# A change to a kernel

A Trainium2 kernel in raw Bass for eight cores. Each change is traced through the code before it is run; then its result is given, and at the end why.

## The inputs

From the reference program:

~~~python
D_MODEL = 1024
BATCH = 4
SEQ = 8192
DEPTH = 1
MIX_WIDTH = D_MODEL
POOL_WIDTH = MIX_WIDTH // 2
POOL_WINDOWS = (2, 4, 8, 16)
N_POOL_GROUPS = len(POOL_WINDOWS)
POOL_GROUP_DIM = POOL_WIDTH // N_POOL_GROUPS
ATTN_WIDTH = MIX_WIDTH - POOL_WIDTH
HEAD_DIM = 64
N_HEADS = ATTN_WIDTH // HEAD_DIM
DILATED_PATTERNS = ((128, 1), (512, 4), (2048, 16))
BLOCK = 128
N_BUCKETS = 32
MAX_DISTANCE = 2048
D_FF = 4 * D_MODEL
NORM_EPS = 1e-6
NEG_INF = -1e30
def setup_inputs(seed: int = 0) -> dict:
    key = jax.random.key(seed)
    ks = jax.random.split(key, 12)
    f32 = jnp.float32
    nrm = lambda k, shape, scale: jax.random.normal(k, shape, f32) * scale
    return {
        "x": nrm(ks[0], (BATCH, SEQ, D_MODEL), 1.0),
        "mix_norm_g": 1.0 + nrm(ks[1], (D_MODEL,), 0.02),
        "w_in": nrm(ks[2], (D_MODEL, POOL_WIDTH + 3 * ATTN_WIDTH), D_MODEL ** -0.5),
        "pool_w": nrm(ks[3], (N_POOL_GROUPS, POOL_GROUP_DIM, POOL_GROUP_DIM), POOL_GROUP_DIM ** -0.5),
        "pool_scale": 1.0 + nrm(ks[4], (POOL_WIDTH,), 0.02),
        "q_norm_g": 1.0 + nrm(ks[5], (HEAD_DIM,), 0.02),
        "k_norm_g": 1.0 + nrm(ks[6], (HEAD_DIM,), 0.02),
        "rel_bias": nrm(ks[7], (N_BUCKETS, N_HEADS), 0.1),
        "w_out": nrm(ks[8], (MIX_WIDTH, D_MODEL), MIX_WIDTH ** -0.5),
        "mlp_norm_g": 1.0 + nrm(ks[9], (D_MODEL,), 0.02),
        "w_up": nrm(ks[10], (D_MODEL, D_FF), D_MODEL ** -0.5),
        "w_down": nrm(ks[11], (D_FF, D_MODEL), D_FF ** -0.5),
    }
~~~

## The kernel

This version passes the check below. Parts that the changes do not touch are left out, as marked.

~~~python
import math
import numpy as np
import concourse.bass as bass
import concourse.mybir as mybir
from concourse.bass_utils import run_bass_kernel_spmd
F32 = mybir.dt.float32
BF16 = mybir.dt.bfloat16
ALU = mybir.AluOpType
AF = mybir.ActivationFunctionType
NCORES = 8
D = 1024
SEQ = 8192
NOWN = 4096
CH = 2048
NCTX = 3 * CH
NBLK = NCTX // 512
DFF = 4096
EPS = 1e-6
NEG = -30000.0
DILS = (1, 4, 16)
POOLW = (2, 4, 8, 16)
NW = 14
def _bucket(n):
    if n < 16:
        return n
    d_f = np.float32(max(n, 1))
    val = np.log(d_f / np.float32(16)) / np.float32(math.log(2048 / 16)) * np.float32(16)
    return min(16 + int(np.int32(val)), 31)
# ... lines 29 to 44 left out
def _host_consts(half):
    oh, mk = _bias_consts()
    invc = np.zeros((128, 64), np.float32)
    for g, w in enumerate(POOLW):
        for r in range(4):
            for il in range(4):
                invc[:, g * 16 + r * 4 + il] = 1.0 / (min(4 * il + r + 1, w) if half == 0 else w)
    hv = np.full((128, 64), 1.0 if half == 1 else 0.0, np.float32)
    return dict(c_oh=oh, c_mk=mk, c_id=np.eye(128, dtype=np.float32), c_invc=invc, c_hv=hv)
class Plan:
    def __init__(self):
        self.steps = []
        self.total = {}
        self.n = {}
        self.banks = list(range(8))
        self.zs = []
        self.ev_end = {}
        self.open = set()
    def count(self, name):
        i = self.n.get(name, 0)
        self.n[name] = i + 1
        return i
    def bump(self, sem, by=1):
        v = self.total.get(sem, 0)
        self.total[sem] = v + by
        return v
    def bank(self, b=None):
        if b is None:
            b = next(x for x in self.banks if x not in self.open)
        self.banks.remove(b)
        self.banks.append(b)
        return b, self.bump("mb%d" % b)
    def add(self, kind, **k):
        k["kind"] = kind
        self.steps.append(k)
        return k
    def join(self, names):
        self.steps.append(dict(kind="JOIN", totals={n: self.total[n] for n in names if n in self.total}))
def x_load(P, b):
    if b:
        P.bump("x_ld%d" % (b % 3), 32)
    P.add("XL", b=b, free_mm=P.n.get("mm_end%d" % (b - 3), 0))
def x_square(P, b, s, eng):
    P.add("XQ", b=b, s=s, eng=eng, n=P.bump("x_sq_" + eng))
def x_sum(P, b, sq):
    bank, use = P.bank()
    P.bump("x_on")
    P.bump("x_rs")
    P.add("XO", b=b, bank=bank, use=use, sq=sq, free=P.ev_end.get(b - 2))
def x_column(P, b):
    P.bump("x_dg")
    P.bump("x_rt")
    P.add("XT", b=b)
def w_load(P, what):
    P.add("WL", what=what, mm=P.total.get("mm", 0))
def w_fold(P, what, kts):
    for kt in kts:
        P.add("WF", what=what, kt=kt, n=P.bump("ws_" + what))
def proj_group(P, pend, b, what, e):
    own = b >= 4
    bank, use = P.bank(e if b == 0 and what == "k" else None)
    mm = P.bump("mm")
    k = dict(b=b, what=what, e=e, bank=bank, use=use, mm=mm)
    P.ev_end[b] = (bank, use)
    if what in ("q", "k"):
        k.update(z=P.count("z"), zn=P.bump("z_mul_" + what), raw_free=P.zs[-4] if len(P.zs) >= 4 else None)
        P.zs.append((what, k["zn"]))
    elif what == "u":
        if own and e == 0:
            P.bump("u_carry")
    P.add("G", **k)
    if what in ("q", "k"):
        pend.append([1, lambda: square_qk(P, k)])
        pend.append([3, lambda: finish_qk(P, k)])
    elif what == "v" and e == 3:
        P.bump("vst", 16)
        uses = [(s["bank"], s["use"]) for s in P.steps if s["kind"] == "G" and s["b"] == b and s["what"] == "v"]
        P.add("VS", b=b, uses=uses)
    elif what == "u" and e == 3 and own:
        uses = [(s["bank"], s["use"]) for s in P.steps if s["kind"] == "G" and s["b"] == b and s["what"] == "u"]
        pend.append([1, lambda: window_a(P, b, 0, uses)])
        pend.append([2, lambda: window_b(P, b, 0, 0)])
        pend.append([2, lambda: window_b(P, b, 0, 1)])
        for g in range(2):
            pend.append([3 + g, lambda g=g: pool_out(P, b, g)])
            pend.append([4 + g, lambda g=g: pool_mix(P, b, g)])
        pend.append([4, lambda: window_a(P, b, 1, uses)])
        for o in range(4):
            pend.append([5 + o, lambda o=o: window_b(P, b, 1, o)])
        for g in range(2, 4):
            pend.append([7 + g, lambda g=g: pool_out(P, b, g)])
            pend.append([8 + g, lambda g=g: pool_mix(P, b, g)])
def square_qk(P, k):
    P.bump("z_sq")
    P.add("ZQ", z=k["z"], bank=k["bank"], use=k["use"])
def finish_qk(P, k):
    z = k["z"]
    bank, use = P.bank()
    P.bump("k_bones")
    P.bump("k_rs")
    P.bump("zst%d" % (z % 5), 16)
    P.add("ZB", z=z, zn=k["zn"], bank=bank, use=use, what=k["what"], e=k["e"], b=k["b"], rs_free=P.zs[z - 2] if z >= 2 else None)
def window_a(P, b, half, uses):
    P.add("WA", b=b, half=half, uses=uses, at=P.bump("w_a", 2), free_wb=P.total.get("w_b", 0), free_up=P.total.get("u_pool", 0))
def window_b(P, b, half, o):
    P.add("WB", b=b, half=half, o=o, at=P.bump("w_b"), w_a=P.total["w_a"], free_up=P.total.get("u_pool", 0))
def pool_out(P, b, g):
    edge = b == 4
    k = dict(b=b, g=g, edge=edge, i=P.bump("u_pool"), w_a=P.total["w_a"], w_b=P.total["w_b"])
    if edge:
        k["edge_n"] = P.bump("u_edge", 2)
    P.add("UP", **k)
def pool_mix(P, b, g):
    bank, use = P.bank()
    i = P.bump("u_mm")
    P.bump("ust%d" % (i % 2), 16)
    P.add("UM", b=b, g=g, i=i, bank=bank, use=use)
def tick(pend):
    for d in pend:
        d[0] -= 1
    while True:
        due = [d for d in pend if d[0] <= 0]
        if not due:
            return
        d = due[0]
        pend.remove(d)
        d[1]()
OWN_ORDER = "u0 q0 u1 u2 q1 u3 v0 q2 v1 q3 v2 k0 v3 k1 k2 k3".split()
HALO_ORDER = "k0 v0 k1 v1 k2 v2 k3 v3".split()
LAST_ORDER = "q0 k0 v0 q1 k1 v1 q2 k2 v2 q3 k3 v3 u0 u1 u2 u3".split()
FIRST_ORDER = "k0 k1 k2 k3 v0 v1 v2 v3".split()
def block_thunks(P, pend, b, sq_next):
    order = LAST_ORDER if b >= 10 else OWN_ORDER if b >= 4 else (["u0", "u1", "u2", "u3"] if b == 3 else []) + (HALO_ORDER if b else FIRST_ORDER)
    n = len(order)
    at = {}
    def put(frac, f):
        at.setdefault(min(n - 1, int(n * frac)), []).append(f)
    if b + 2 < NBLK and b:
        put(0, lambda: x_load(P, b + 2))
    if b == 0:
        put(0.4, lambda: w_fold(P, "v", range(8)))
    if b in (1, 2):
        what = "uq"[b - 1]
        put(0, lambda: w_load(P, what))
        for s in range(4):
            put(0.55 + 0.12 * s, lambda s=s: w_fold(P, what, (2 * s, 2 * s + 1)))
    if b + 1 < NBLK:
        for s in range(4):
            put(0.25 + 0.1 * s, lambda s=s: x_square(P, b + 1, s, sq_next))
        put(0.75, lambda: x_sum(P, b + 1, sq_next))
        put(0.9, lambda: x_column(P, b + 1))
    def thunk(i):
        proj_group(P, pend, b, order[i][0], int(order[i][1]))
        for f in at.get(i, ()):
            f()
        tick(pend)
        if i == n - 1:
            P.n["mm_end%d" % b] = P.total["mm"]
    return [lambda i=i: thunk(i) for i in range(n)]
def table_first(P):
    uses = [P.bank() for _ in range(3)]
    P.bump("f_mm", 3)
    P.bump("fd_st", 16)
    P.add("TF", uses=uses)
def table_load(P, pw):
    P.bump("hk_ld%d" % pw, 16)
    P.add("TH", pw=pw)
def table_exp(P, pw, hg):
    P.bump("t_exp")
    P.add("TM", pw=pw, hg=hg)
def convert(P):
    i = P.count("conv")
    P.bump("conv_o" if i < 2 else "conv_u" if i < 10 else "conv_d%d" % (i - 10), 16)
    P.add("CONV", i=i)
def unit_list():
    units = [(2, -1, [(2 * i, 0), (2 * i + 1, 0)]) for i in range(8)]
    for g in range(4):
        units += [(0, g, [(0, 4 * g), (0, 4 * g + 1)]), (0, g, [(0, 4 * g + 2), (0, 4 * g + 3)])]
        units += [(1, g, [(0, g), (1, g)]), (1, g, [(2, g), (3, g)])]
    return units
UNITS = unit_list()
def pair_loads(P, c, j):
    pi = (c - 1) * 4 + j
    kl_free = (pi - 1) * 48 if pi >= 2 else 0
    out = [(kl_free, "KL", dict(c=c, j=j, slot=pi % 2, use=pi // 2, free=kl_free))]
    for hh in range(2):
        H = 2 * pi + hh
        fr = 24 * (H - 1) if pi else 0
        out.append((fr, "QL", dict(c=c, j=j, hh=hh, free=fr)))
    first = (pi - 1) * 48 + 24
    out.append((first + 8 if pi else 0, "VL2", dict(c=c, j=j, use=pi, free=first + 8 if pi else 0)))
    for g in range(-1, 4):
        fr = first + 8 + 4 * (min(g + 1, 3) + 1)
        out.append((fr if pi else 0, "VL1", dict(c=c, j=j, g=g, use=pi, free=fr if pi else 0)))
    return out
def emit_load(P, kind, k):
    if kind == "KL":
        P.bump("kl%d" % k["slot"], 16)
        k["stores"] = {n: P.total[n] for n in ("zst0", "zst1", "zst2", "zst3", "zst4")}
    elif kind == "QL":
        P.bump("ql%d" % k["hh"], 16)
        k["stores"] = {n: P.total[n] for n in ("zst0", "zst1", "zst2", "zst3", "zst4")}
    elif kind == "VL2":
        P.bump("vl2", 32)
        k["stores"] = {"vst": P.total["vst"]}
    else:
        P.bump("vl1_%d" % (k["g"] + 1), 32)
        k["stores"] = {"vst": P.total["vst"]}
    P.add(kind, **k)
PROJ_SEMS = ("x_ld0 x_ld1 x_ld2 x_sq_act x_sq_pool x_on x_rs x_dg x_rt mm u_carry u_pool u_edge u_mm ust0 ust1 w_a w_b "
             "z_sq k_bones k_rs z_mul_q z_mul_k zst0 zst1 zst2 zst3 zst4 vst").split()
def attention(P, pend, loads, fill, conv_at):
    n = 2 * 8 * 24
    fill = list(fill)
    for idx in range(0, n + 2, 2):
        for i in ((idx, idx + 1) if idx < n else ()):
            H, s = i // 24, i % 24
            p, g, blocks = UNITS[s]
            c, j, hh = 1 + H // 8, (H % 8) // 2, H % 2
            bank = 2 + i % 2
            use = P.bump("mb%d" % bank)
            P.bump("sc")
            P.bump("p_mul")
            P.add("S", c=c, i=i, H=H, s=s, p=p, blocks=blocks, j=j, hh=hh, bank=bank, use=use)
        while fill and fill[0][0] <= idx + 1:
            fill.pop(0)[1]()
        if idx in conv_at:
            convert(P)
        tick(pend)
        tick(pend)
        for i in ((idx - 2, idx - 1) if idx >= 2 else ()):
            H, s = i // 24, i % 24
            p, g, blocks = UNITS[s]
            c, j, hh = 1 + H // 8, (H % 8) // 2, H % 2
            P.bump("pv")
            P.add("PV", c=c, i=i, H=H, s=s, p=p, blocks=blocks, j=j, hh=hh,
                  sums=None if i else [P.total["mb%d" % b] for b in range(4, 8)])
            if s >= 8 and s % 4 == 3:
                on = P.bump("o_ln")
                P.bump("o_cp")
                P.add("ON", H=H, hh=hh, g=g, i=i, on=on, pair=H // 2)
                if hh:
                    def ex(H=H, j=j, c=c, g=g, on=on):
                        y = P.bump("o_ex")
                        P.bump("y_mul")
                        P.bump("yst%d" % (y % 2), 16)
                        P.add("OY", pair=H // 2, j=j, c=c, g=g, y=y, on=on)
                    pend.append([2, ex])
            for ld in [x for x in loads if x[0] <= i + 1 and (x[2]["c"] == 1 or P.n.get("kv_end"))]:
                loads.remove(ld)
                emit_load(P, ld[1], ld[2])
    while pend:
        tick(pend)
    assert not fill
def spread(fill, start, end):
    return [(start + int((end - start) * i / len(fill)), f) for i, f in enumerate(fill)]
def mlp_items():
    items = [("o", 0, m, 0) for m in range(8)] + [("n", 0, 0, 0)] + [("-", 0, 0, 0)] * 8
    for B in range(8):
        items += [("u", B, f, 0) for f in range(32)]
        for gi in range(32):
            items.append(("d", B, gi // 4, gi % 4))
            if B < 7:
                if gi < 16 and gi % 2 == 0:
                    items.append(("o", B + 1, gi // 2, 0))
                if gi == 20:
                    items.append(("n", B + 1, 0, 0))
    return items
ITEMS = mlp_items()
TILES = [it for it in ITEMS if it[0] in "oud"]
TILE_AT = {it: w for w, it in enumerate(TILES)}
def load_weight(P):
    w = P.count("lw")
    if w < len(TILES):
        P.bump("wr%d" % (w % NW), 16)
        P.add("LW", wt=w, tile=TILES[w])
def first_weights(P):
    for _ in range(NW):
        load_weight(P)
def load_mix(P, B):
    P.bump("mix_ld", 16)
    P.add("LM", B=B, stores={n: P.total[n] for n in ("ust0", "ust1", "yst0", "yst1")},
          free=TILE_AT[("o", B - 1, 7, 0)] + 1 if B else 0)
def load_resid(P, B):
    P.bump("xr_ld%d" % (B % 2), 16)
    P.add("XR", B=B)
def mlp_item(P, it):
    what, B, m, q = it
    if what == "-":
        return
    if what == "n":
        bank, use = P.bank()
        P.bump("c_on")
        P.bump("c_rs")
        P.bump("c_nm", 8)
        P.add("CN", B=B, bank=bank, use=use)
        return
    w = TILE_AT[it]
    P.bump("wc")
    if what == "o":
        bank, use = P.bank()
        P.bump("c_sq")
        P.add("CO", B=B, m=m, wt=w, bank=bank, use=use, ct_free=TILE_AT[("u", B - 1, 31, 0)] + 1 if B else 0)
    elif what == "u":
        bank, use = P.bank()
        P.bump("ff")
        P.add("CU", B=B, f=m, wt=w, u=P.count("u"), bank=bank, use=use, ff_free=TILE_AT[("d", B - 1, 7, 3)] + 1 if B else 0)
        if B < 7 and m == 4:
            load_resid(P, B + 1)
        if B < 7 and m == 28:
            load_mix(P, B + 1)
    else:
        if q == 0:
            P.d_bank = P.bank()
            P.open.add(P.d_bank[0])
        bank, use = P.d_bank
        if q == 3:
            P.open.discard(bank)
            P.banks.remove(bank)
            P.banks.append(bank)
            P.bump("st%d" % ((B % 2) * 8 + m), 16)
        P.add("CD", B=B, m=m, q=q, wt=w, bank=bank, use=use)
    load_weight(P)
def make_plan():
    P = Plan()
    pend = []
# ... lines 371 to 376 left out
    P.add("GJ")
    P.banks = [4, 5, 6, 7, 0, 1, 2, 3]
    x_sum(P, 0, "act")
    x_column(P, 0)
    for b in range(4):
        for i, t in enumerate(block_thunks(P, pend, b, "act")):
            t()
            if b == 3 and i == 8:
                table_first(P)
    tab = [lambda pw=pw: table_load(P, pw) for pw in range(6)]
    tab += [lambda pw=pw, hg=hg: table_exp(P, pw, hg) for pw in range(6) for hg in range(2)]
    for b in range(4, 8):
        for i, t in enumerate(block_thunks(P, pend, b, "act" if b < 7 else "pool")):
            t()
            if tab and i % 3 == 1:
                tab.pop(0)()
            if i == 12 and b in (5, 7):
                convert(P)
    for t in tab:
        t()
    while pend:
        tick(pend)
    loads = [ld for c in (1, 2) for j in range(4) for ld in pair_loads(P, c, j)]
    for ld in [x for x in loads if x[0] == 0]:
        loads.remove(ld)
        emit_load(P, ld[1], ld[2])
    P.banks = [b for b in P.banks if b < 2]
    def kv_end():
        P.n["kv_end"] = 1
    def joined():
        P.join(PROJ_SEMS)
        first_weights(P)
        load_resid(P, 0)
    proj = [t for b in range(8, 12) for t in block_thunks(P, pend, b, "pool")]
    for t in proj[:16]:
        t()
    items = [lambda it=it: mlp_item(P, it) for it in ITEMS]
    cut = ITEMS.index(("u", 3, 20, 0))
    fill = spread(proj[16:], 0, 180)
    fill += [(172, kv_end), (192, joined), (194, lambda: load_mix(P, 0))] + spread(items[:cut], 198, 386)
    fill.sort(key=lambda x: x[0])
    attention(P, pend, loads, fill, tuple(range(6, 150, 18)) + tuple(range(152, 232, 10)))
    P.banks += [2, 3]
    for t in items[cut:]:
        t()
    return P
def build():
    nc = bass.Bass("TRN2", target_bir_lowering=False)
    def din(name, shape, dt=F32):
        return nc.dram_tensor(name, list(shape), dt, kind="ExternalInput").ap()
    xT = din("xT", [NBLK, 128, 8 * 512])
# ... lines 428 to 443 left out
    out = nc.dram_tensor("out", [8, 8, 128, 512], F32, kind="ExternalOutput").ap()
    wo_bf = nc.dram_tensor("wo_bf", [2, 128, 4096], BF16).ap()
    wup_bf = nc.dram_tensor("wup_bf", [8, 128, 4096], BF16).ap()
    wdn_bf = nc.dram_tensor("wdn_bf", [8, 128, 4096], BF16).ap()
    fd = nc.dram_tensor("fd", [8, 1536], F32).ap()
    ksc = nc.dram_tensor("ksc", [4, 128, NCTX], BF16).ap()
    qsc = nc.dram_tensor("qsc", [4, 128, NOWN], BF16).ap()
    vsc = nc.dram_tensor("vsc", [4, NCTX, 192], BF16).ap()
    mixs = nc.dram_tensor("mixs", [8, 128, NOWN], BF16).ap()
    def sb(name, shape, dt):
        return nc.alloc_sbuf_tensor(name, list(shape), dt)
    ARENA = 210432
    arena = sb("arena", [128, ARENA // 2], BF16)
# ... lines 457 to 461 left out
    ps = nc.alloc_psum_tensor("ps", [128, 8 * 512], F32)
    def bank(i):
        return ps[:, i * 512:(i + 1) * 512]
    class Carver:
        def __init__(self, at=0):
            self.at = at
        def take(self, nbytes, dt=BF16):
            a = arena[:, self.at // 2:(self.at + nbytes) // 2]
            self.at += nbytes
            assert self.at <= ARENA, self.at
            return a if dt == BF16 else a.bitcast(F32)
    invc = small[:, 0:64]
    pscale = small[:, 64:68]
# ... lines 475 to 483 left out
    A = Carver()
    winv = A.take(32768).rearrange("p (u k e) -> p u k e", u=4, k=8)
    aT = [A.take(8192).rearrange("p (k t) -> p k t", k=8) for _ in range(3)]
    xsq = A.take(8192).rearrange("p (k t) -> p k t", k=8)
    rstd = [A.take(2048, F32) for _ in range(2)]
    raw = [A.take(2048, F32) for _ in range(4)]
    sq = [A.take(1024) for _ in range(3)]
    rsqk = [A.take(2048, F32) for _ in range(2)]
    zs = [A.take(1024) for _ in range(5)]
    diag = A.take(2048, F32).rearrange("p (e t) -> p e t", e=4)
    identf = A.take(512, F32)
    vs = A.take(6144).rearrange("p (j r d) -> p j r d", j=4, r=4)
    ub = A.take(8448, F32).rearrange("p (g r c) -> p g r c", g=4, r=4)
    ubf = ub.rearrange("p g r c -> p g (r c)")
    l1 = A.take(4224, F32).rearrange("p (g r c) -> p g r c", g=2, r=4)
    l1f = l1.rearrange("p g r c -> p g (r c)")
    l2 = A.take(4224, F32).rearrange("p (g r c) -> p g r c", g=2, r=4)
    pooled = [A.take(1024) for _ in range(2)]
    us = [A.take(1024) for _ in range(2)]
    C_END = A.at
    tabs = A.take(12288)
    tabv = tabs.rearrange("p (n w q) -> p n w q", n=24, w=2)
    mark = A.at
    Kr = [A.take(8192).rearrange("p (w t) -> p w t", w=2) for _ in range(2)]
    qr = [A.take(4096) for _ in range(2)]
# ... lines 509 to 511 left out
    PT = [A.take(1024) for _ in range(4)]
    num = A.take(8192, F32)
    rden = A.take(8192, F32)
    ys = [A.take(1024) for _ in range(2)]
    T = Carver(mark)
    ohs = T.take(6144, F32)[0:32, :]
    mks = T.take(6144, F32)[0:8, :]
    fs = T.take(6144, F32)[0:8, :]
    rb = T.take(32, F32)[0:32, :]
    wst = [T.take(16384, F32).rearrange("p (k e) -> p k e", k=8) for _ in range(2)]
    hk = [T.take(4096, F32).rearrange("p (h q) -> p h q", h=8) for _ in range(6)]
    C = Carver()
    wring = [C.take(2048).rearrange("p (k c) -> p k c", k=8) for _ in range(NW)]
    cT = C.take(8192).rearrange("p (k t) -> p k t", k=8)
    ffT = C.take(32768).rearrange("p (f t) -> p f t", f=32)
    hT = [C.take(16384, F32).rearrange("p (m t) -> p m t", m=8) for _ in range(2)]
    mixb = C.take(8192).rearrange("p (k t) -> p k t", k=8)
    rl = [C.take(2048, F32) for _ in range(2)]
    rstc = C.take(2048, F32)
    assert C.at <= C_END, C.at
    class Once:
        def __init__(self, e):
            self.e = e
            self.passed = {}
        def wait_ge(self, sem, value):
            if self.passed.get(sem.name, 0) < value:
                self.passed[sem.name] = value
                self.e.wait_ge(sem, value)
    P = make_plan()
    names = sorted(set(P.total) | {"ld_act", "ld_pool", "g_mix", "idn", "eps", "gq", "hvc", "v_ones", "xp0", "xp1", "xp2", "xp3",
                                   "wl_k0", "wl_k1", "wl_k2", "wl_k3", "wl_v0", "wl_v1", "wl_v2", "wl_v3", "wl_u", "wl_q", "q_zero"})
    S = {n: nc.alloc_semaphore(name=n) for n in names}
    def r4(ap):
        return ap.rearrange("p (r a) -> p r a", r=4)
    def qcols(t, p, r, n):
        if p == 0:
            v = t.rearrange("p (b r a) -> p b r a", b=4, r=4)
            return v[:, n // 4, :, 32 * (n % 4):32 * (n % 4) + 32]
        if p == 1:
            return t[:, 512 * n + 128 * r:512 * n + 128 * r + 128]
        v = t.rearrange("p (b c) -> p b c", b=4)
        o = 128 * (r % 4) + r // 4
        return v[:, :, o:o + 125:4]
    def kcols(t, p, r, n):
        o = 128 * DILS[p] * n + r
        return t[:, o:o + 127 * DILS[p] + 1:DILS[p]]
    def vstat(p, r, n, wh, hh):
        n = n - 1 + wh
        if p == 2:
            t = X2[:, wh, r, :]
        else:
            t = X1[:, n + 1, :] if p == 0 else X1[:, 17 + 4 * (n + 1) + r, :]
        return t[:, 64 * hh:64 * hh + 128]
    def pe(e):
        ew = Once(e)
        ew.wait_ge(S["eps"], 5)
        for k in P.steps:
# ... lines 569 to 603 left out
            elif kind == "ZB":
                ew.wait_ge(S["z_sq"], k["z"] + 1)
                if k["use"]:
                    ew.wait_ge(S["mb%d" % k["bank"]], k["use"])
                e.matmul(bank(k["bank"]), lhsT=bones[:], rhs=sq[k["z"] % 3], start=True, stop=True).then_inc(S["k_bones"], 1)
            elif kind == "UM":
                ew.wait_ge(S["ld_pool"], 16)
# ... lines 611 to 706 left out
    def act(e):
        ew = Once(e)
# ... lines 709 to 720 left out
        for k in P.steps:
# ... lines 722 to 739 left out
            elif kind == "ZQ":
                z = k["z"]
                ew.wait_ge(S["mb%d" % k["bank"]], k["use"] + 1)
                if z >= 3:
                    ew.wait_ge(S["k_bones"], z - 2)
                e.activation(out=sq[z % 3], in_=raw[z % 4], func=AF.Square).then_inc(S["z_sq"], 1)
            elif kind == "ZB":
                z = k["z"]
                ew.wait_ge(S["k_bones"], z + 1)
                if k["rs_free"]:
                    ew.wait_ge(S["z_mul_" + k["rs_free"][0]], k["rs_free"][1] + 1)
                e.activation(out=rsqk[z % 2], in_=bank(k["bank"]), func=AF.Ln, scale=1.0 / 64, bias=eps_t).then_inc(S["mb%d" % k["bank"]], 1)
                ew.wait_ge(S["mb%d" % k["bank"]], k["use"] + 1)
                e.activation(out=rsqk[z % 2], in_=rsqk[z % 2], func=AF.Exp, scale=-0.5).then_inc(S["k_rs"], 1)
            elif kind == "UM":
                i = k["i"]
# ... lines 756 to 759 left out
            elif kind == "TM":
# ... lines 761 to 768 left out
                else:
                    src = bass.AP(src.tensor, src.offset + 127, [list(src.ap[0]), [128, 4], [-1, 128]])
                e.activation(out=dst, in_=src, func=AF.Exp).then_inc(S["t_exp"], 1)
            elif kind == "S":
                i, b = k["i"], k["bank"]
# ... lines 774 to 808 left out
    def dve(e):
        ew = Once(e)
# ... lines 811 to 818 left out
        for k in P.steps:
# ... lines 820 to 839 left out
            elif kind == "G":
                b, what, ei, bk = k["b"], k["what"], k["e"], k["bank"]
                if what != "v":
                    ew.wait_ge(S["x_rs"], b + 1)
                    ew.wait_ge(S["mm"], k["mm"] + 1)
                if what == "u":
                    if ei == 0 and b >= 4:
                        if b > 4:
                            ew.wait_ge(S["u_pool"], 4 * (b - 4))
                        e.tensor_copy(out=ub[:, :, :, 0:4], in_=ub[:, :, :, 128:132]).then_inc(S["u_carry"], 1)
                    if b >= 4:
                        ew.wait_ge(S["u_carry"], b - 3)
                        e.tensor_tensor(out=ub[:, ei, :, 4:132], in0=r4(bank(bk)), in1=r4(rstd[b % 2]), op=ALU.mult).then_inc(S["mb%d" % bk], 1)
                    else:
                        e.tensor_tensor(out=ub[:, ei, :, 128:132], in0=bank(bk)[:, 0:16].rearrange("p (r c) -> p r c", r=4),
                                        in1=r4(rstd[b % 2])[:, :, 124:128], op=ALU.mult).then_inc(S["mb%d" % bk], 1)
                elif what == "v":
                    ew.wait_ge(S["x_rt"], b + 1)
                    ew.wait_ge(S["mm"], k["mm"] + 1)
                    if b and ei == 0:
                        ew.wait_ge(S["vst"], 16 * b)
                    if ei == 0 and b == 0:
                        ew.wait_ge(S["hvc"], 16)
                        hva = bass.AP(hvt.tensor, hvt.offset, [list(hvt.ap[0]), [0, 4], [0, 4], [1, 64]])
                        e.tensor_copy(out=vs[:, :, :, 64:128], in_=hva).then_inc(S["v_ones"], 1)
                    elif ei == 0 and b == 4:
                        e.memset(vs[:, :, :, 64:128], 1.0).then_inc(S["v_ones"], 1)
                    dst = vs[:, :, ei, :].rearrange("p j (t d) -> p j t d", t=3)[:, :, 0:3:2, :]
                    e.tensor_scalar(out=dst, in0=bank(bk).rearrange("p (j t d) -> p j t d", j=4, t=2), scalar1=rtok[b % 2][:, ei:ei + 1],
                                    scalar2=None, op0=ALU.mult).then_inc(S["mb%d" % bk], 1)
                else:
                    if k["raw_free"]:
                        ew.wait_ge(S["z_mul_" + k["raw_free"][0]], k["raw_free"][1] + 1)
                    e.tensor_tensor(out=raw[k["z"] % 4], in0=bank(bk), in1=rstd[b % 2], op=ALU.mult).then_inc(S["mb%d" % bk], 1)
            elif kind == "ZB":
                z = k["z"]
                if k["what"] == "q":
                    if not z_first:
                        ew.wait_ge(S["ld_act"], 144)
                        e.scalar_tensor_tensor(out=gq_s, in0=gq_s, scalar=0.125, in1=gk_s, op0=ALU.mult, op1=ALU.mult).then_inc(S["gq"], 1)
                        z_first.append(z)
                    ew.wait_ge(S["gq"], 1)
                    ew.wait_ge(S["k_rs"], z + 1)
                    if z >= 5:
                        ew.wait_ge(S["zst%d" % (z % 5)], 16 * (z // 5))
                    e.scalar_tensor_tensor(out=zs[z % 5], in0=raw[z % 4], scalar=gq_s, in1=rsqk[z % 2],
                                           op0=ALU.mult, op1=ALU.mult).then_inc(S["z_mul_q"], 1)
            elif kind == "WA":
                g0 = 2 * k["half"]
                for (bk, use) in k["uses"]:
                    ew.wait_ge(S["mb%d" % bk], use + 1)
                if k["free_up"]:
# ... lines 892 to 897 left out
            elif kind == "UP":
                i, g, b = k["i"], k["g"], k["b"]
                src = (l1[:, 0], l2[:, 1], l1[:, 0], l2[:, 1])[g]
                dst = r4(pooled[i % 2])
                ew.wait_ge(S["w_b"], k["w_b"])
                ew.wait_ge(S["w_a"], k["w_a"])
                if i >= 2:
                    ew.wait_ge(S["u_mm"], i - 1)
                t = e.scalar_tensor_tensor(out=dst, in0=src[:, :, 4:132], scalar=1.0 / POOLW[g], in1=ub[:, g, :, 4:132],
                                           op0=ALU.mult, op1=ALU.subtract)
                if not k["edge"]:
                    t.then_inc(S["u_pool"], 1)
                else:
# ... lines 911 to 915 left out
                    ew.wait_ge(S["u_edge"], k["edge_n"] + 2)
                    e.tensor_tensor(out=dst[:, :, 0:4], in0=t16.rearrange("p (r c) -> p r c", r=4), in1=ub[:, g, :, 4:8],
                                    op=ALU.subtract).then_inc(S["u_pool"], 1)
            elif kind == "TF":
                for i, (b, use) in enumerate(k["uses"]):
                    ew.wait_ge(S["f_mm"], i + 1)
                    e.tensor_tensor(out=fs[:, i * 512:(i + 1) * 512], in0=bank(b)[0:8, :],
                                    in1=mks[:, i * 512:(i + 1) * 512], op=ALU.add).then_inc(S["mb%d" % b], 1)
            elif kind == "TM" and k["pw"] == 0 and k["hg"] == 1:
                ew.wait_ge(S["fd_st"], 16)
                e.memset(qr[0][64:128, :], 0.0).then_inc(S["q_zero"], 1)
# ... lines 927 to 965 left out
    def pool(e):
        ew = Once(e)
        e.dma_start(out=hvt, in_=c_hv).then_inc(S["hvc"], 16)
        for k in P.steps:
# ... lines 970 to 993 left out
            elif kind == "ZB":
                z = k["z"]
                if k["what"] == "k":
                    ew.wait_ge(S["k_rs"], z + 1)
                    if z >= 5:
                        ew.wait_ge(S["zst%d" % (z % 5)], 16 * (z // 5))
                    e.tensor_tensor(out=zs[z % 5].rearrange("p (a r) -> p r a", r=4), in0=r4(raw[z % 4]), in1=r4(rsqk[z % 2]),
                                    op=ALU.mult).then_inc(S["z_mul_k"], 1)
            elif kind == "WB":
                o = k["o"]
                ew.wait_ge(S["w_a"], k["w_a"])
                if k["at"]:
                    ew.wait_ge(S["w_b"], k["at"])
                if k["free_up"]:
                    ew.wait_ge(S["u_pool"], k["free_up"])
# ... lines 1009 to 1034 left out
    def sp(e):
        ew = Once(e)
        for what in "kv":
# ... lines 1038 to 1040 left out
        for k in P.steps:
            kind = k["kind"]
            if kind == "WL":
                what = k["what"]
                ew.wait_ge(S["ws_" + ("k" if what == "u" else "v")], 8)
                ew.wait_ge(S["mm"], k["mm"])
                e.dma_start(out=wst["uq".index(what)].rearrange("p k e -> p (k e)"),
                            in_=w_in["uqkv".index(what)]).then_inc(S["wl_" + what], 16)
            elif kind == "VS":
                b = k["b"]
                for (bk, use) in k["uses"]:
                    ew.wait_ge(S["mb%d" % bk], use + 1)
                ew.wait_ge(S["v_ones"], 1 if b < 4 else 2)
                dst = vsc[:, b * 512:(b + 1) * 512, :].rearrange("j (i r) d -> i j (r d)", r=4)
                e.dma_start(out=dst, in_=vs.rearrange("p j r d -> p j (r d)")).then_inc(S["vst"], 16)
            elif kind == "ZB":
                z, b, j = k["z"], k["b"], k["e"]
                ew.wait_ge(S["z_mul_" + k["what"]], k["zn"] + 1)
                dst = ksc[j, :, b * 512:(b + 1) * 512] if k["what"] == "k" else qsc[j, :, (b - 4) * 512:(b - 3) * 512]
                e.dma_start(out=dst, in_=zs[z % 5]).then_inc(S["zst%d" % (z % 5)], 16)
            elif kind == "UM":
                i, b = k["i"], k["b"]
                ew.wait_ge(S["mb%d" % k["bank"]], k["use"] + 1)
                e.dma_start(out=mixs[k["g"], :, (b - 4) * 512:(b - 3) * 512], in_=us[i % 2]).then_inc(S["ust%d" % (i % 2)], 16)
            elif kind == "TF":
                for b, use in k["uses"]:
                    ew.wait_ge(S["mb%d" % b], use + 1)
                e.dma_start(out=fd, in_=fs).then_inc(S["fd_st"], 16)
            elif kind == "TH":
                pw = k["pw"]
                ew.wait_ge(S["fd_st"], 16)
                e.dma_start(out=hk[pw], in_=bass.AP(fd.tensor, pw * 256 + 1, [[1, 128], [1536, 8], [1, 128]])).then_inc(S["hk_ld%d" % pw], 16)
            elif kind == "KL":
                c, j, slot = k["c"], k["j"], k["slot"]
                ew.wait_ge(S["t_exp"], 12)
                for n, v in k["stores"].items():
                    ew.wait_ge(S[n], v)
                if k["free"]:
                    ew.wait_ge(S["sc"], k["free"])
                e.dma_start(out=Kr[slot], in_=ksc[j, :, (c - 1) * CH:(c + 1) * CH].rearrange("p (w t) -> p w t", w=2)).then_inc(S["kl%d" % slot], 16)
            elif kind == "QL":
                c, j, hh = k["c"], k["j"], k["hh"]
                ew.wait_ge(S["t_exp"], 12)
                ew.wait_ge(S["q_zero"], 2)
                for n, v in k["stores"].items():
                    ew.wait_ge(S[n], v)
                if k["free"]:
# ... lines 1088 to 1090 left out
            elif kind == "VL2":
                c, j = k["c"], k["j"]
                for n, v in k["stores"].items():
                    ew.wait_ge(S[n], v)
                if k["free"]:
# ... lines 1096 to 1099 left out
            elif kind == "VL1":
                c, j, g = k["c"], k["j"], k["g"]
                for n, v in k["stores"].items():
                    ew.wait_ge(S[n], v)
                if k["free"]:
# ... lines 1105 to 1116 left out
            elif kind == "JOIN":
                for n, v in k["totals"].items():
                    ew.wait_ge(S[n], v)
            elif kind == "LM":
                for n, v in k["stores"].items():
                    ew.wait_ge(S[n], v)
                if k["free"]:
                    ew.wait_ge(S["wc"], k["free"])
                e.dma_start(out=mixb, in_=mixs[:, :, k["B"] * 512:(k["B"] + 1) * 512].rearrange("k p t -> p k t")).then_inc(S["mix_ld"], 16)
            elif kind == "XR":
                B = k["B"]
# ... lines 1128 to 1150 left out
        for i in range(16):
            ew.wait_ge(S["st%d" % i], P.total["st%d" % i])
    sqbase = {k["b"]: k["n"] for k in P.steps if k["kind"] == "XQ" and k["s"] == 0}
    with nc.allow_non_contiguous_dma(reason="small constant loads"), nc.Block() as block:
# ... lines 1155 to 1160 left out
_NC_CACHE = {}
# ... lines 1162 to 1199 left out
~~~

## The check

Each version is built for the chip and then run in the instruction-level simulator with its race detector on. The run must end, and the outputs must be finite and agree with the reference within bounds. A version can fail by a data race, a semaphore race, a deadlock, NaN or inf, wrong values, a read of memory that it has not written, or a refusal by the build. The simulator fills memory that was never written with NaN and refuses most reads of bytes that still belong to an earlier tile.

## Change 1, to the kernel above

~~~diff
--- before.py
+++ after.py
@@ -100,6 +100,10 @@
 def w_fold(P, what, kts):
     for kt in kts:
         P.add("WF", what=what, kt=kt, n=P.bump("ws_" + what))
+POOL_GROUPS = (1, 2, 2, 3, 5, 4, 6, 4, 5, 6, 7, 8, 9, 11, 10, 12)
+POOL_PAIRS = (1, 1, 1, 2, 3, 2, 3, 2, 3, 3, 3, 3, 5, 6, 5, 6)
+def vs_buffer(b):
+    return b % 2 if b < 8 else 0
 def proj_group(P, pend, b, what, e):
     own = b >= 4
     bank, use = P.bank(e if b == 0 and what == "k" else None)
@@ -112,28 +116,33 @@
     elif what == "u":
         if own and e == 0:
             P.bump("u_carry")
+    if what == "v":
+        k["vs_free"] = P.total.get("vst%d" % vs_buffer(b), 0)
     P.add("G", **k)
     if what in ("q", "k"):
         pend.append([1, lambda: square_qk(P, k)])
-        pend.append([3, lambda: finish_qk(P, k)])
+        pend.append([2 if P.n.get("pairs") else 3, lambda: finish_qk(P, k)])
     elif what == "v" and e == 3:
-        P.bump("vst", 16)
+        vb = vs_buffer(b)
+        P.bump("vst%d" % vb, 16)
         uses = [(s["bank"], s["use"]) for s in P.steps if s["kind"] == "G" and s["b"] == b and s["what"] == "v"]
-        P.add("VS", b=b, uses=uses)
+        P.add("VS", b=b, vb=vb, uses=uses)
     elif what == "u" and e == 3 and own:
         uses = [(s["bank"], s["use"]) for s in P.steps if s["kind"] == "G" and s["b"] == b and s["what"] == "u"]
-        pend.append([1, lambda: window_a(P, b, 0, uses)])
-        pend.append([2, lambda: window_b(P, b, 0, 0)])
-        pend.append([2, lambda: window_b(P, b, 0, 1)])
+        late = POOL_PAIRS if P.n.get("pairs") else POOL_GROUPS
+        at = iter(late)
+        pend.append([next(at), lambda: window_a(P, b, 0, uses)])
+        pend.append([next(at), lambda: window_b(P, b, 0, 0)])
+        pend.append([next(at), lambda: window_b(P, b, 0, 1)])
         for g in range(2):
-            pend.append([3 + g, lambda g=g: pool_out(P, b, g)])
-            pend.append([4 + g, lambda g=g: pool_mix(P, b, g)])
-        pend.append([4, lambda: window_a(P, b, 1, uses)])
+            pend.append([next(at), lambda g=g: pool_out(P, b, g)])
+            pend.append([next(at), lambda g=g: pool_mix(P, b, g)])
+        pend.append([next(at), lambda: window_a(P, b, 1, uses)])
         for o in range(4):
-            pend.append([5 + o, lambda o=o: window_b(P, b, 1, o)])
+            pend.append([next(at), lambda o=o: window_b(P, b, 1, o)])
         for g in range(2, 4):
-            pend.append([7 + g, lambda g=g: pool_out(P, b, g)])
-            pend.append([8 + g, lambda g=g: pool_mix(P, b, g)])
+            pend.append([next(at), lambda g=g: pool_out(P, b, g)])
+            pend.append([next(at), lambda g=g: pool_mix(P, b, g)])
 def square_qk(P, k):
     P.bump("z_sq")
     P.add("ZQ", z=k["z"], bank=k["bank"], use=k["use"])
@@ -174,7 +183,7 @@
 LAST_ORDER = "q0 k0 v0 q1 k1 v1 q2 k2 v2 q3 k3 v3 u0 u1 u2 u3".split()
 FIRST_ORDER = "k0 k1 k2 k3 v0 v1 v2 v3".split()
 def block_thunks(P, pend, b, sq_next):
-    order = LAST_ORDER if b >= 10 else OWN_ORDER if b >= 4 else (["u0", "u1", "u2", "u3"] if b == 3 else []) + (HALO_ORDER if b else FIRST_ORDER)
+    order = LAST_ORDER if b == 7 or b >= 10 else OWN_ORDER if b >= 4 else (["u0", "u1", "u2", "u3"] if b == 3 else []) + (HALO_ORDER if b else FIRST_ORDER)
     n = len(order)
     at = {}
     def put(frac, f):
@@ -197,7 +206,8 @@
         proj_group(P, pend, b, order[i][0], int(order[i][1]))
         for f in at.get(i, ()):
             f()
-        tick(pend)
+        if not P.n.get("pairs"):
+            tick(pend)
         if i == n - 1:
             P.n["mm_end%d" % b] = P.total["mm"]
     return [lambda i=i: thunk(i) for i in range(n)]
@@ -246,13 +256,13 @@
         k["stores"] = {n: P.total[n] for n in ("zst0", "zst1", "zst2", "zst3", "zst4")}
     elif kind == "VL2":
         P.bump("vl2", 32)
-        k["stores"] = {"vst": P.total["vst"]}
+        k["stores"] = {n: P.total[n] for n in ("vst0", "vst1")}
     else:
         P.bump("vl1_%d" % (k["g"] + 1), 32)
-        k["stores"] = {"vst": P.total["vst"]}
+        k["stores"] = {n: P.total[n] for n in ("vst0", "vst1")}
     P.add(kind, **k)
 PROJ_SEMS = ("x_ld0 x_ld1 x_ld2 x_sq_act x_sq_pool x_on x_rs x_dg x_rt mm u_carry u_pool u_edge u_mm ust0 ust1 w_a w_b "
-             "z_sq k_bones k_rs z_mul_q z_mul_k zst0 zst1 zst2 zst3 zst4 vst").split()
+             "z_sq k_bones k_rs z_mul_q z_mul_k zst0 zst1 zst2 zst3 zst4 vst0 vst1").split()
 def attention(P, pend, loads, fill, conv_at):
     n = 2 * 8 * 24
     fill = list(fill)
@@ -271,7 +281,6 @@
         if idx in conv_at:
             convert(P)
         tick(pend)
-        tick(pend)
         for i in ((idx - 2, idx - 1) if idx >= 2 else ()):
             H, s = i // 24, i % 24
             p, g, blocks = UNITS[s]
@@ -289,7 +298,7 @@
                         P.bump("y_mul")
                         P.bump("yst%d" % (y % 2), 16)
                         P.add("OY", pair=H // 2, j=j, c=c, g=g, y=y, on=on)
-                    pend.append([2, ex])
+                    pend.append([1, ex])
             for ld in [x for x in loads if x[0] <= i + 1 and (x[2]["c"] == 1 or P.n.get("kv_end"))]:
                 loads.remove(ld)
                 emit_load(P, ld[1], ld[2])
@@ -385,22 +394,19 @@
                 table_first(P)
     tab = [lambda pw=pw: table_load(P, pw) for pw in range(6)]
     tab += [lambda pw=pw, hg=hg: table_exp(P, pw, hg) for pw in range(6) for hg in range(2)]
+    loads = [ld for c in (1, 2) for j in range(4) for ld in pair_loads(P, c, j)]
     for b in range(4, 8):
         for i, t in enumerate(block_thunks(P, pend, b, "act" if b < 7 else "pool")):
             t()
-            if tab and i % 3 == 1:
+            if tab and i % 2 == 1:
                 tab.pop(0)()
-            if i == 12 and b in (5, 7):
+            if (b, i) in ((4, 8), (5, 2), (5, 10), (6, 2), (6, 10)):
                 convert(P)
-    for t in tab:
-        t()
-    while pend:
-        tick(pend)
-    loads = [ld for c in (1, 2) for j in range(4) for ld in pair_loads(P, c, j)]
-    for ld in [x for x in loads if x[0] == 0]:
-        loads.remove(ld)
-        emit_load(P, ld[1], ld[2])
-    P.banks = [b for b in P.banks if b < 2]
+            if b == 7 and i == 14:
+                assert not tab
+                for ld in [x for x in loads if x[0] == 0]:
+                    loads.remove(ld)
+                    emit_load(P, ld[1], ld[2])
     def kv_end():
         P.n["kv_end"] = 1
     def joined():
@@ -408,14 +414,16 @@
         first_weights(P)
         load_resid(P, 0)
     proj = [t for b in range(8, 12) for t in block_thunks(P, pend, b, "pool")]
-    for t in proj[:16]:
+    for t in proj[:6]:
         t()
+    P.banks = [b for b in P.banks if b < 2]
+    P.n["pairs"] = 1
     items = [lambda it=it: mlp_item(P, it) for it in ITEMS]
     cut = ITEMS.index(("u", 3, 20, 0))
-    fill = spread(proj[16:], 0, 180)
-    fill += [(172, kv_end), (192, joined), (194, lambda: load_mix(P, 0))] + spread(items[:cut], 198, 386)
+    fill = spread(proj[6:], 0, 160)
+    fill += [(154, kv_end), (176, joined), (186, lambda: load_mix(P, 0))] + spread(items[:cut], 190, 386)
     fill.sort(key=lambda x: x[0])
-    attention(P, pend, loads, fill, tuple(range(6, 150, 18)) + tuple(range(152, 232, 10)))
+    attention(P, pend, loads, fill, tuple(range(4, 144, 14)) + (206, 222, 238))
     P.banks += [2, 3]
     for t in items[cut:]:
         t()
@@ -492,7 +500,7 @@
     zs = [A.take(1024) for _ in range(5)]
     diag = A.take(2048, F32).rearrange("p (e t) -> p e t", e=4)
     identf = A.take(512, F32)
-    vs = A.take(6144).rearrange("p (j r d) -> p j r d", j=4, r=4)
+    vs = [A.take(6144).rearrange("p (j r d) -> p j r d", j=4, r=4)]
     ub = A.take(8448, F32).rearrange("p (g r c) -> p g r c", g=4, r=4)
     ubf = ub.rearrange("p g r c -> p g (r c)")
     l1 = A.take(4224, F32).rearrange("p (g r c) -> p g r c", g=2, r=4)
@@ -519,6 +527,8 @@
     fs = T.take(6144, F32)[0:8, :]
     rb = T.take(32, F32)[0:32, :]
     wst = [T.take(16384, F32).rearrange("p (k e) -> p k e", k=8) for _ in range(2)]
+    vs.append(T.take(6144).rearrange("p (j r d) -> p j r d", j=4, r=4))
+    T.at = mark + 26688
     hk = [T.take(4096, F32).rearrange("p (h q) -> p h q", h=8) for _ in range(6)]
     C = Carver()
     wring = [C.take(2048).rearrange("p (k c) -> p k c", k=8) for _ in range(NW)]
@@ -856,15 +866,16 @@
                 elif what == "v":
                     ew.wait_ge(S["x_rt"], b + 1)
                     ew.wait_ge(S["mm"], k["mm"] + 1)
-                    if b and ei == 0:
-                        ew.wait_ge(S["vst"], 16 * b)
-                    if ei == 0 and b == 0:
+                    vb = vs_buffer(b)
+                    if k["vs_free"]:
+                        ew.wait_ge(S["vst%d" % vb], k["vs_free"])
+                    if ei == 0 and b < 2:
                         ew.wait_ge(S["hvc"], 16)
                         hva = bass.AP(hvt.tensor, hvt.offset, [list(hvt.ap[0]), [0, 4], [0, 4], [1, 64]])
-                        e.tensor_copy(out=vs[:, :, :, 64:128], in_=hva).then_inc(S["v_ones"], 1)
-                    elif ei == 0 and b == 4:
-                        e.memset(vs[:, :, :, 64:128], 1.0).then_inc(S["v_ones"], 1)
-                    dst = vs[:, :, ei, :].rearrange("p j (t d) -> p j t d", t=3)[:, :, 0:3:2, :]
+                        e.tensor_copy(out=vs[vb][:, :, :, 64:128], in_=hva).then_inc(S["v_ones"], 1)
+                    elif ei == 0 and b in (4, 5):
+                        e.memset(vs[vb][:, :, :, 64:128], 1.0).then_inc(S["v_ones"], 1)
+                    dst = vs[vb][:, :, ei, :].rearrange("p j (t d) -> p j t d", t=3)[:, :, 0:3:2, :]
                     e.tensor_scalar(out=dst, in0=bank(bk).rearrange("p (j t d) -> p j t d", j=4, t=2), scalar1=rtok[b % 2][:, ei:ei + 1],
                                     scalar2=None, op0=ALU.mult).then_inc(S["mb%d" % bk], 1)
                 else:
@@ -1050,9 +1061,9 @@
                 b = k["b"]
                 for (bk, use) in k["uses"]:
                     ew.wait_ge(S["mb%d" % bk], use + 1)
-                ew.wait_ge(S["v_ones"], 1 if b < 4 else 2)
+                ew.wait_ge(S["v_ones"], min(b + 1, 2) if b < 4 else min(b - 1, 4))
                 dst = vsc[:, b * 512:(b + 1) * 512, :].rearrange("j (i r) d -> i j (r d)", r=4)
-                e.dma_start(out=dst, in_=vs.rearrange("p j r d -> p j (r d)")).then_inc(S["vst"], 16)
+                e.dma_start(out=dst, in_=vs[k["vb"]].rearrange("p j r d -> p j (r d)")).then_inc(S["vst%d" % k["vb"]], 16)
             elif kind == "ZB":
                 z, b, j = k["z"], k["b"], k["e"]
                 ew.wait_ge(S["z_mul_" + k["what"]], k["zn"] + 1)
@@ -1069,6 +1080,8 @@
             elif kind == "TH":
                 pw = k["pw"]
                 ew.wait_ge(S["fd_st"], 16)
+                ew.wait_ge(S["ws_u"], 8)
+                ew.wait_ge(S["ws_q"], 8)
                 e.dma_start(out=hk[pw], in_=bass.AP(fd.tensor, pw * 256 + 1, [[1, 128], [1536, 8], [1, 128]])).then_inc(S["hk_ld%d" % pw], 16)
             elif kind == "KL":
                 c, j, slot = k["c"], k["j"], k["slot"]
~~~

### Trace

1. Hunks in order.
- `POOL_GROUPS`, `POOL_PAIRS`, `vs_buffer`: two delay tables; buffer b%2 for b<8, else 0.
- `proj_group`: `vs_free`, semaphores `vst0`/`vst1` for `vst`, new delays for ZB, WA, WB, UP, UM.
- `block_thunks`: b=7 takes `LAST_ORDER`; in pairs mode the thunk does not tick.
- `emit_load`, `PROJ_SEMS`: the renamed semaphores.
- `attention`: one tick per pair; `ex` delay 1.
- `make_plan`: table steps at odd i, conversions moved, the flush `while pend: tick(pend)` removed, first loads at b=7, i=14, bank cut after 6 thunks of b=8, new fill marks.
- `build`: `vs` becomes a list; vs[1] lies in T after wst; `T.at = mark + 26688` for hk.
- `dve` G/v, `sp` VS and `sp` TH: buffer choice, `v_ones` counts, two added `ws` waits.

2. Semaphore counts for vs. `vst0` serves b=0,2,4,6,8..11 and `vst1` serves 1,3,5,7. `vs_free` is the total before the block's own VS: b=1 gives 0, b=3 gives 16, b=5 gives 32, b=8 gives 64 on vst0. `v_ones` is raised at b=0,1,4,5. VS needs min(b+1,2): 1,2,2,2; then min(b-1,4): 3,4,4,4. The increments all come from the vector engine, so the counts close. Both names are in `P.total`, hence in `S`.

3. The T bytes, relative to mark. ohs 0..6144, mks ..12288, fs ..18432, rb ..18464, wst[0] ..34848, wst[1] ..51232, vs[1] 51232..57376. hk restarts at 26688: 26688, 30784, 34880, 38976, 43072, and hk[5] 47168..51264. Does hk stay below vs[1]? 26688 + 6*4096 = 51264, and vs[1] starts at 51232. They share 32 bytes: in hk[5] this is h=7, q=120..127; in vs[1] it is j=0, r=0, d=0..15.
The overlap with wst is covered by the new waits `ws_u` 8 and `ws_q` 8. Nothing there speaks of vs[1].

4. Are those 32 bytes live in both tiles at once? At b=4 the odd i are 1,3,5,7,9,11, giving TH pw=0..5; i=13,15 give TM pw=0. Block 5 gives TM pw=1..4, and block 6, i=1 and 3, gives TM pw=5. So hk[5] is filled from block 4, i=11, and read in block 6.
In between, v0 of block 5 (index 6 of OWN_ORDER) does `dst = vs[vb][:, :, ei, :]` with vb=1, ei=0, whose t=0 part covers d=0..63, the shared bytes included.
The vector engine's waits before that write are `x_rt`, `mm` and `vst1` ≥ 32. The hk[5] transfer raises `hk_ld5`, and its consumer is the exponential of TM pw=5 in block 6. No printed wait puts the vector write after `hk_ld5`, or after the exponential's read.

5. Could the queue order save it? VS of b=3 reads vs[1] and TH pw=5 later writes the same 32 bytes from the same issuing engine. TH waits `fd_st`, `ws_u` and `ws_q`, and not `vst1` ≥ 32. The Trainium skill's DMA page says two DMAs through one engine or queue are not ordered; the completion semaphore is the only order. So that pair is open too. Even granting the queue an order, the vector write of step 4 would need some later store's completion. The first q ZB of block 5 that waits for a k store of block 4 is q1's (nine z after that block's q0, so its wait is on k0's); q1 is at index 4, and with delay 3 its ZB comes in the tick after index 6, behind the v0 write. The finding stands: a DMA write and a vector write of the same bytes are unordered. Values would also suffer, as exp of hk[5] could read v data.

6. The removed flush. Do pending pool steps of b=7 still precede whoever waits on them? With LAST_ORDER, u3 of b=7 is index 15, so the pool steps are appended there. The tick of that thunk emits WA half 0 (delay 1); WB comes at 2, UP0 at 3, UP1 at 4, UP2 at 9, UP3 at 10. The next thunk is proj[0], b=8, OWN_ORDER, whose first group is u0. On the vector engine that group runs `ew.wait_ge(S["u_pool"], 4 * (b - 4))`, that is 16. Blocks 4, 5 and 6 have given 12. The four UP steps of b=7 are vector instructions that raise `u_pool`, and they follow this G in `P.steps`. The vector engine waits on its own later work for ever. This is a certain hang at block 8, with no schedule that avoids it.

7. Other block borders. b=6 to 7: u3 is index 5 of OWN_ORDER, so UP3 comes about index 14, before u0 of b=7 at index 12? Counting: appended at index 5, the tick there leaves 9 of UP3's 10, so UP3 is emitted in the tick of index 14. LAST_ORDER applies to b=7 itself, and u0 of b=7 comes after all 16 of block 6, so this closes. b=10 to 11: twelve groups of q, k and v precede u0, leaving six pairs or more; UP3's pair delay is 5.

8. First loads at b=7, i=14. v3 is index 11, so VS of b=7 is in the `vst1` total. k3 is index 10, and its ZB is emitted in the tick of index 12. Blocks 0..7 of ksc and 4..7 of qsc are stored and counted. `tab` holds 18 entries and 8+8+2 odd slots are used by block 6, i=3, so `assert not tab` holds. The placement of X1 and X2 is left out, so their overlap with vs[1] is not judged.

9. The qr[0] memset at TM pw=0 covers 16384..20480, part of wst[0]. By then the vector engine has waited `mm` for u groups at b=3, which need the folded u weights, so this seems ordered, although the fold's waits are left out.

10. Weighing. Two faults stand: the 32 shared bytes of hk[5] and vs[1], touched without order in blocks 4 to 6, and the vector engine's self-wait at block 8. The hang is certain, but it lies three blocks later; the unordered accesses execute well before it, and a detector that goes by ordering would report them on every schedule. The forecast is a data race first, with the hang as the alternative if the overlap went unreported.

Verdict before the run: it fails with a data race (chance of passing: 2 in 100).

### Result

The version failed with a data race.

~~~text
RaceCondition: Single-core race (core 0)
WRITE(arena) without proper synchronization with prior op WRITE(arena) that updates hk_ld5 to 16, but this WRITE only waited on hk_ld5 >= 0. The prior op is SDMA packets on HWDGE queue of SP (qSPDynamicHW) engines 0,1,2,3,4,5,6,7,8,9,10,11,12,13,14,15 (#42 on engine 0).
Prior Instruction I-20164 :  SP DMACopy out=[dt.float32@arena_set+44816:[[52608, 128], [128, 8], [1, 128]]] in=[dt.float32@fd_set+1281:[[1, 128], [1536, 8], [1, 128]]] queue=qSPDynamicHW mode=Copy oob_is_err=True cce_op=AluOpType.bypass single_packet=False ant_dge_precooked=True  update:S[hk_ld5]+=16
Current Instruction I-17027 : DVE TensorScalarPtr out=[dt.bfloat16@arena_set+91664:[[105216, 128], [768, 4], [128, 2], [1, 64]]] in=[dt.float32@ps_set+2048:[[4096, 128], [1, 512]], dt.float32@small_set+116:[[120, 128], [1, 1]]] op0=AluOpType.mult reverse0=False op1=AluOpType.bypass reverse1=False apply_transpose=False is_tensor_scalar_addr=False is_scalar_tensor_tensor=False is_tensor_tensor_scan=False negate_second_output=False  update:S[mb4]++1
~~~

## Trying a fix

Step 3 found the first fault. Element 44816 of float32 is byte 179264, so `hk[5]` ends at 183360; element 91664 of bfloat16 is byte 183328, where `vs[1]` starts. Step 4 gives the missing `hk_ld5` wait. Step 6's self-wait on `u_pool` must be mended too.

~~~diff
--- before.py
+++ after.py
@@ -184,5 +184,5 @@
 FIRST_ORDER = "k0 k1 k2 k3 v0 v1 v2 v3".split()
 def block_thunks(P, pend, b, sq_next):
-    order = LAST_ORDER if b == 7 or b >= 10 else OWN_ORDER if b >= 4 else (["u0", "u1", "u2", "u3"] if b == 3 else []) + (HALO_ORDER if b else FIRST_ORDER)
+    order = LAST_ORDER if b >= 7 else OWN_ORDER if b >= 4 else (["u0", "u1", "u2", "u3"] if b == 3 else []) + (HALO_ORDER if b else FIRST_ORDER)
     n = len(order)
     at = {}
@@ -251,5 +251,5 @@
     if kind == "KL":
         P.bump("kl%d" % k["slot"], 16)
-        k["stores"] = {n: P.total[n] for n in ("zst0", "zst1", "zst2", "zst3", "zst4")}
+        k["stores"] = {n: P.total[n] for n in ("zst0", "zst1", "zst2", "zst3", "zst4", "vst1")}
     elif kind == "QL":
         P.bump("ql%d" % k["hh"], 16)
@@ -529,5 +529,5 @@
     wst = [T.take(16384, F32).rearrange("p (k e) -> p k e", k=8) for _ in range(2)]
     vs.append(T.take(6144).rearrange("p (j r d) -> p j r d", j=4, r=4))
-    T.at = mark + 26688
+    T.at = mark + 26656
     hk = [T.take(4096, F32).rearrange("p (h q) -> p h q", h=8) for _ in range(6)]
     C = Carver()
~~~

`hk` now ends at 51232, exactly where `vs[1]` begins; its lower edge stays in `wst`, which the two `ws` waits cover. With `LAST_ORDER` from block 7 on, twelve groups precede each u0, so UP3 is emitted first. `KL` also waits for `vst1`, because attention tiles likely reuse the bytes of `vs[1]`. The main risks are left-out waits and placements in attention, where the earlier fill might expose a further race. Passing is somewhat more likely than not. Chance of passing: 69 in 100.

The patched version passed the check.

The pass bears out that `hk` and `vs[1]` no longer share bytes, and that no other fault stops the run; the patched version was not run on a chip. The `LAST_ORDER` line was not tested alone. The `vst1` wait before `KL` rests on a guess at left-out placements and orders more than the reported fault needs; whether an attention tile needs it cannot be told from the printed lines.

## Why change 1 failed

The deciding rule comes from the code and the message: a DMA write and a later vector write of the same bytes need an order between them, by a wait on the first one's completion count or on something ordered behind it, or separate bytes. Where the first data is still to be read, the second write must also wait for that read. A wait on `hk_ld5` alone would therefore not have cured this version. In the unchanged kernel `vs` was carved before `mark` and `hk` followed `wst`, so the two shared none. A chip would be harmed, by the code: the exponential of pw=5 reads `hk[5]` in block 6, after the v0 write, so either v data enters the table or a late DMA corrupts v.

The trace in hindsight. Step 3 decided it, by adding up the bytes; step 4 supplied the order. Both hold.

The result settles which of the two faults is reported first, and that nothing unprinted on the vector engine waited for `hk_ld5`. The store-against-load pair of step 5 was not reported, and step 5 went too far in calling it open because only a completion semaphore orders two DMAs. Within one ring a later packet's write comes after an earlier packet's read. Both DMAs are issued by SP and have the 128 partitions outermost, so where a partition's packets fall on the same engine in both, the store's read comes before the load's write. A write after an earlier write has no such order. The self-wait of step 6 recounts correctly (`u_pool` 16 wanted, 12 given, the other four behind it on the vector engine) but was never run by itself; the patched version lacks it, since `b >= 7` puts twelve groups before u0 of block 8. Steps 8 and 9 leaned on left-out lines and said so.

To carry over. When a change resets a carver's offset by a literal so that tiles reuse a dead region, add up the last tile's end in bytes against the next live buffer, and where they overlap, check that some wait orders the two buffers' uses, reads included.
